# A change to a kernel

A Trainium2 kernel in Tile for eight cores. Each change is traced through the code before it is run; then its result is given, and at the end why.

## The inputs

From the reference program:

~~~python
D_MODEL = 1024
BATCH = 1
SEQ = 512
DEPTH = 2
GRID_W = 64
CTX_LEN = 256
D_FF = ((8 * D_MODEL // 3 + 255) // 256) * 256
HALF_STEP = 0.5
N_MOD = 9
RMS_EPS = 1e-6
NEG_INF = -1e30
CONV_CH = D_MODEL // 4
CONV_K = 3
POOL_CH = D_MODEL // 4
POOL_WINDOWS = (2, 4, 8, 16)
POOL_GROUP = POOL_CH // 4
NA_HEAD_DIM = 64
NA_CH = D_MODEL // 2
NA_HEADS = NA_CH // NA_HEAD_DIM
NA_KH_MAX = 8
NA_KW = 16
NA_QC = 16
NA_KB = NA_QC + NA_KW - 1
D_MIX = CONV_CH + POOL_CH + NA_CH
OFF_B = CONV_CH
OFF_C = 2 * CONV_CH
OFF_P = 3 * CONV_CH
OFF_Q = 3 * CONV_CH + POOL_CH
OFF_K = OFF_Q + NA_CH
OFF_V = OFF_K + NA_CH
D_IN = OFF_V + NA_CH
kernel_name = 'hybrid_conv_pool_neighbourhood_macaron_dit'
_drawn_inputs = setup_float32
def setup_float32(seed: int = 0) -> dict:
    key = jax.random.key(0)
    ks = jax.random.split(key, 16)
    f32 = jnp.float32
    nrm = lambda k, shape, s: jax.random.normal(k, shape, f32) * s
    return {
        'x': nrm(ks[0], (BATCH, SEQ, D_MODEL), 1.0),
        'c': nrm(ks[1], (BATCH, D_MODEL), 1.0),
        'ctx': nrm(ks[2], (BATCH, CTX_LEN, D_MODEL), 1.0),
        'c_ctx': nrm(ks[3], (D_MODEL,), 1.0),
        'w_mod': nrm(ks[4], (DEPTH, D_MODEL, N_MOD * D_MODEL), 0.5 * D_MODEL ** -0.5),
        'b_mod': nrm(ks[5], (DEPTH, N_MOD * D_MODEL), 0.01),
        'norm_g': 1.0 + nrm(ks[6], (DEPTH, 3, D_MODEL), 0.02),
        'ffn_w_in': nrm(ks[7], (DEPTH, 2, D_MODEL, 2 * D_FF), D_MODEL ** -0.5),
        'ffn_w_out': nrm(ks[8], (DEPTH, 2, D_FF, D_MODEL), D_FF ** -0.5),
        'w_in': nrm(ks[9], (DEPTH, D_MODEL, D_IN), D_MODEL ** -0.5),
        'conv_w': nrm(ks[10], (DEPTH, CONV_K, CONV_CH), CONV_K ** -0.5),
        'pool_w': nrm(ks[11], (DEPTH, len(POOL_WINDOWS), POOL_GROUP, POOL_GROUP), POOL_GROUP ** -0.5),
        'pool_scale': 1.0 + nrm(ks[12], (DEPTH, POOL_CH), 0.1),
        'rpb': nrm(ks[13], (DEPTH, NA_HEADS, 2 * NA_KH_MAX - 1, 2 * NA_KW - 1), 0.1),
        'w_out': nrm(ks[14], (DEPTH, D_MIX, D_MODEL), D_MIX ** -0.5),
        'final_g': 1.0 + nrm(ks[15], (D_MODEL,), 0.02),
    }
def setup_float32(seed=0):
    import zlib
    import numpy as np
    out = dict(_drawn_inputs(seed))
    spreads = {}
    factors = {'b_mod': 3.664, 'norm_g': 4.777, 'pool_scale': 10.053, 'rpb': 55.624, 'final_g': 8.216}
    for name, (base, spread) in spreads.items():
        noise = np.random.default_rng([zlib.crc32(name.encode()), seed]).standard_normal(out[name].shape)
        drawn = base * np.exp(spread * noise) if base else spread * noise
        out[name] = __import__('jax').numpy.asarray(drawn.astype(out[name].dtype))
    for name, factor in factors.items():
        out[name] = (out[name] * factor).astype(out[name].dtype)
    return out
def setup_inputs():
    return {k: jnp.asarray(v).astype(jnp.bfloat16) for k, v in setup_float32(0).items()}
~~~

## The kernel

This version passes the check below.

~~~python
import ml_dtypes
import numpy as np
import concourse.bass as bass
from concourse import mybir
BF = mybir.dt.bfloat16
F32 = mybir.dt.float32
I32 = mybir.dt.int32
ACT = mybir.ActivationFunctionType
ALU = mybir.AluOpType
AXL = mybir.AxisListType
R8 = ("core_a", "core_b", "hbm")
D = 1024
FF = 352
KT = ((0, 128), (128, 128), (256, 96))
EPS = 1e-6
NEG = -1e30
MAGIC = 0x5F3759DF
BLOCKS = ((0, 1), (0, 1, 2), (1, 2, 3), (2, 3))
OFF_Q, OFF_K, OFF_V = 1024, 1536, 2048
GROUPS = [list(range(8))]
def input_shard_spec():
    return {
        "x": (None, R8, None),
        "ctx": (None, R8, None),
        "ffn_w_out": (None, None, R8, None),
        "conv_w": (None, None, R8),
        "rpb": (None, R8, None, None),
        "pool_w": (None, ("core_a", "core_b"), "hbm", None),
        "pool_scale": (None, ("core_a", "core_b")),
    }
def pool_matrix(n, w):
    t = np.arange(n)
    left = w // 2
    lo = np.clip(t - left, 0, n)
    hi = np.clip(t + w - left, 0, n)
    tp = t[:, None]
    m = ((tp >= lo) & (tp < hi)) / (hi - lo)[None, :]
    return m - np.eye(n)
def tables():
    bf = ml_dtypes.bfloat16
    r, c = np.meshgrid(np.arange(8), np.arange(16), indexing="ij")
    tok = np.stack([(r * 64 + b * 16 + c).reshape(-1) for b in range(4)])
    r2, c2 = np.meshgrid(np.arange(8), np.arange(32), indexing="ij")
    tok_out = np.concatenate([(r2 * 64 + s * 32 + c2).reshape(-1) for s in range(2)])
    px, pc = [], []
    for w in (2, 4, 8, 16):
        m = pool_matrix(512, w)
        px.append(np.stack([m[tok[b]][:, tok_out] for b in range(4)], axis=1))
        m = pool_matrix(256, w)
        pc.append(np.stack([m[:128], m[128:]], axis=1))
    pool = np.concatenate(
        [np.stack(px).reshape(4, 128, 2048), np.stack(pc).reshape(4, 128, 512)], axis=2
    )
    mask = np.zeros((128, 10, 16), np.float32)
    cq = 15 - (np.arange(128) % 16)
    n = 0
    for j, blocks in enumerate(BLOCKS):
        q = 16 * j + cq
        start = np.clip(q - 8, 0, 48)
        for b in blocks:
            k = 16 * b + np.arange(16)
            ok = (k[None] >= start[:, None]) & (k[None] < start[:, None] + 16)
            mask[:, n] = np.where(ok, 0.0, NEG)
            n += 1
    eye = np.eye(128)
    hi = float(np.float32(EPS * D / 64).astype(bf))
    eps = np.full((128, 32), EPS * D / 64 - hi)
    eps[:64] = hi
    const = np.concatenate([eye, np.full((128, 128), 1 / D), eps, eye[::-1], mask.reshape(128, 160)], axis=1)
    return pool.astype(bf), const.astype(bf)
class Kernel:
    def __init__(self, tc, ins, outs):
        self.tc, self.nc, self.ins, self.out = tc, tc.nc, ins, outs[0]
        self.sem_next = 0
    def send(self, dst, src, **pattern):
        cc = self.cc
        sem = cc.sems[self.sem_next]
        self.sem_next += 1
        inc = cc.remote_dma_broadcast_einops(dst[:], src[:], remote_sem=sem, **pattern)
        cc.wait_inc(sem, inc, acquire=[dst[:]])
    def no_dep(self, later, earlier):
        for a in later:
            for b in earlier:
                self.tc.declare_no_dep(a.ins, b.ins, reason="disjoint parts of one PSUM tile")
    def gather(self, dst, src):
        self.send(dst, src, repeat="R p f -> S p R f")
    def alltoall(self, dst, src):
        self.send(dst, src, rearrange="R p S f -> S p R f")
    def load(self, out, in_, eng=None, after=None):
        d = (eng or self.nc.sync).dma_start(out=out, in_=in_)
        if after is not None:
            self.tc.add_manual_dep(
                d.ins, after.ins.name,
                mybir.DependencyInfo(mybir.DependencyClass.Sync, mybir.DependencyReason.DATA),
                reason="paced load")
        return d
    def plan(self, key, cost, out, in_):
        self.queue.append((key, cost, out, in_))
    def pop(self, budget):
        self.credit = min(self.credit + budget, 2.4) if budget else 0.0
        while self.queue and self.credit >= self.queue[0][1] - 0.3:
            self.credit -= self.pop1()
    def pop1(self):
        key, cost, out, in_ = self.queue.pop(0)
        self.load(out, in_, after=self.mark)
        return cost
    def need(self, key):
        while any(q[0] == key for q in self.queue):
            self.pop1()
    def modulation(self, wm, ntile, bias, land, name):
        nc = self.nc
        ps = self.pss.tile([128, 16, 2], F32, name="ps_mod", tag="S")
        for t in range(ntile):
            for j in range(8):
                nc.tensor.matmul(
                    ps[:, t, :], lhsT=wm[:, j, t * 128 : (t + 1) * 128], rhs=self.sc[:, j],
                    start=(j == 0), stop=(j == 7),
                )
        mine = self.res.tile([128, ntile * 2], F32, name=f"mod_{name}")
        self.mark = nc.vector.tensor_tensor(
            mine[:].rearrange("p (t v) -> p t v", v=2), ps[:, :ntile, :],
            bias[:].unsqueeze(2).to_broadcast([128, ntile, 2]), ALU.add,
        )
        self.gather(land, mine)
    v3 = staticmethod(lambda ap: ap.rearrange("p (m t) -> p m t", t=32))
    @staticmethod
    def per_m(ap):
        return ap.unsqueeze(2).to_broadcast([128, 8, 32])
    def square(self, s):
        sq = self.tmp.tile([128, 256], BF, name="sq")
        self.nc.scalar.activation(sq[:], self.x[s][:], ACT.Square)
        self.sq[s] = sq
    def mean_square(self, ss, s):
        nc, sq = self.nc, self.sq[s]
        nc.tensor.matmul(ss, lhsT=self.ones, rhs=self.eps, start=True, stop=False)
        for m in range(8):
            nc.tensor.matmul(ss, lhsT=self.ones, rhs=sq[:, m * 32 : (m + 1) * 32], start=False, stop=(m == 7))
    def rsqrt(self, ss, n, mid=None):
        nc = self.nc
        y = self.tmp.tile([128, 96], F32, name="rs0")
        nc.vector.tensor_scalar(y[:, :n].bitcast(I32), ss.bitcast(I32), -0.5, float(MAGIC), ALU.mult, ALU.add)
        if mid:
            mid()
        for it in range(2):
            a = self.tmp.tile([128, 96], F32, name="rsa")
            nc.vector.scalar_tensor_tensor(a[:, :n], y[:, :n], -0.5, y[:, :n], ALU.mult, ALU.mult)
            b = self.tmp.tile([128, 96], F32, name="rsb")
            nc.vector.tensor_tensor(b[:, :n], a[:, :n], ss, ALU.mult)
            y2 = self.tmp.tile([128, 96], F32, name=f"rs{it + 1}")
            nc.vector.scalar_tensor_tensor(y2[:, :n], b[:, :n], 1.5, y[:, :n], ALU.add, ALU.mult)
            y = y2
        return y
    def rstd(self, s, mid=None):
        ss = self.pss.tile([128, 32], F32, name="ps_ss", tag="S")
        self.mean_square(ss[:], s)
        return self.rsqrt(ss[:], 32, mid)[:, :32].unsqueeze(1).to_broadcast([128, 8, 32])
    def b1(self, s, part=3):
        nc, land, x = self.nc, self.yland[s], self.x[s]
        if part & 1:
            t1 = self.tmp.tile([128, 4, 256], BF, name="t1")
            nc.vector.tensor_tensor(t1[:], land[:, 0:4, :], land[:, 4:8, :], ALU.add)
            t2 = self.t2 = self.tmp.tile([128, 2, 256], BF, name="t2")
            nc.vector.tensor_tensor(t2[:], t1[:, 0:2, :], t1[:, 2:4, :], ALU.add)
        if part & 2:
            t2 = self.t2
            t3 = self.tmp.tile([128, 256], F32, name="t3", bufs=1)
            nc.vector.tensor_tensor(t3[:], t2[:, 0, :], t2[:, 1, :], ALU.add)
            nc.vector.tensor_tensor(x[:], x[:], t3[:], ALU.add)
    def b1_pe(self, s):
        nc, land, x = self.nc, self.yland[s], self.x[s]
        ps = self.psy.tile([128, 256], F32, name="ps_sum", tag="Y")
        for r in range(8):
            nc.tensor.matmul(ps[:], lhsT=self.ident, rhs=land[:, r, :], start=(r == 0), stop=(r == 7))
        nc.vector.tensor_tensor(x[:], x[:], ps[:], ALU.add)
        self.square(s)
    def b2(self, s, l, n, eng=None, mid=None):
        nc, x, v3 = self.nc, self.x[s], self.v3
        xs = self.tmp.tile([128, 256], F32, name="xs")
        (eng or nc.gpsimd).tensor_tensor(v3(xs[:]), v3(x[:]), self.per_m(self.G[l, n, s]), ALU.mult)
        rb = self.rstd(s, mid)
        hs = self.tmp.tile([128, 256], F32, name="hs")
        nc.vector.tensor_tensor(v3(hs[:]), v3(xs[:]), rb, ALU.mult)
        h = self.tmp.tile([128, 256], BF, name=f"h{s}")
        nc.vector.tensor_tensor(v3(h[:]), v3(hs[:]), self.per_m(self.shift[l, n, s]), ALU.add)
        self.gather(self.hland[s], h)
    def b2_ss(self, s):
        ss = self.pss.tile([128, 32], F32, name="ps_ss", tag="S")
        self.mean_square(ss[:], s)
        ms = self.ms[s] = self.tmp.tile([128, 32], F32, name="ms")
        self.nc.vector.tensor_copy(ms[:], ss[:])
    def pool_norm(self, s, g):
        x, v3, pool = self.x[s], self.v3, self.nc.gpsimd
        ms = self.ms[s]
        new = lambda name: self.tmp.tile([128, 32], F32, name=name, bufs=1)
        xs = self.tmp.tile([128, 256], F32, name="xs")
        pool.tensor_tensor(v3(xs[:]), v3(x[:]), self.per_m(g), ALU.mult)
        y = new("pr0")
        pool.tensor_scalar(y[:].bitcast(I32), ms[:].bitcast(I32), -0.5, float(MAGIC), ALU.mult, ALU.add)
        for it in range(2):
            a, b, c, y2 = new("pra"), new("prb"), new("prc"), new(f"pr{it + 1}")
            pool.tensor_tensor(a[:], y[:], y[:], ALU.mult)
            pool.tensor_tensor(b[:], a[:], ms[:], ALU.mult)
            pool.tensor_scalar(c[:], b[:], -0.5, 1.5, ALU.mult, ALU.add)
            pool.tensor_tensor(y2[:], c[:], y[:], ALU.mult)
            y = y2
        return xs, y[:].unsqueeze(1).to_broadcast([128, 8, 32])
    def b2_pool(self, s, l, n):
        v3, pool = self.v3, self.nc.gpsimd
        xs, rb = self.pool_norm(s, self.G[l, n, s])
        hs = self.tmp.tile([128, 256], F32, name="hs")
        pool.tensor_tensor(v3(hs[:]), v3(xs[:]), rb, ALU.mult)
        h = self.tmp.tile([128, 256], BF, name=f"h{s}")
        pool.tensor_tensor(v3(h[:]), v3(hs[:]), self.per_m(self.shift[l, n, s]), ALU.add)
        self.gather(self.hland[s], h)
    def y_store(self, y, ps, mp, i, gate, eng):
        dst = y[:].rearrange("p S (m t) -> p m S t", t=32)[:, 2 * mp + i]
        src = ps[:, i, :].rearrange("p (S t) -> p S t", t=32)
        sc = gate[:, 2 * mp + i : 2 * mp + i + 1]
        if eng:
            self.mark = self.nc.vector.tensor_scalar(dst, src, sc, None, ALU.mult)
        else:
            self.mark = self.nc.scalar.activation(dst, src, ACT.Copy, scale=sc)
        return self.mark
    def ffn(self, s, l, n, vec=(), loads=(1.1, 1.1, 1.1, 1.1)):
        nc = self.nc
        w1, w2 = self.w1[l, n], self.w2[l, n]
        gate = self.gate[l, 2 * n, s]
        land = self.hland[s][:].rearrange("p R (m t) -> p R m t", t=32)
        g = self.gpool.tile([128, 3, 256], BF, name="g")
        for kt, (o, sz) in enumerate(KT):
            ps = self.psa.tile([128, 2, 256], F32, name="ps_ab", tag="A")
            for half in range(2):
                for m in range(8):
                    c0 = half * FF + o
                    nc.tensor.matmul(ps[:sz, half, :], lhsT=w1[:, m, c0 : c0 + sz], rhs=land[:, :, m, :], start=(m == 0), stop=(m == 7))
            th = self.tmp.tile([128, 256], F32, name="th")
            self.mark = nc.scalar.activation(th[:sz, :], ps[:sz, 0, :], ACT.Tanh, scale=0.5)
            u = self.tmp.tile([128, 256], F32, name="u")
            nc.vector.scalar_tensor_tensor(u[:sz, :], th[:sz, :], 1.0, ps[:sz, 0, :], ALU.add, ALU.mult)
            nc.vector.tensor_tensor(g[:sz, kt, :], u[:sz, :], ps[:sz, 1, :], ALU.mult)
            self.pop(loads[kt])
            yield
        def mm(ps, i, m, kt):
            sz = KT[kt][1]
            return nc.tensor.matmul(ps[:, i, :], lhsT=w2[:sz, kt, m * 128 : (m + 1) * 128], rhs=g[:sz, kt, :],
                             start=(i == 0 and kt == 0), stop=(i == 1 and kt == 2))
        y = self.ypool.tile([128, 8, 256], BF, name=f"y{s}", tag="y", bufs=2)
        late = self.pss.tile([128, 4, 256], F32, name="ps_y2", tag="S")
        pss = [self.psy.tile([128, 2, 256], F32, name="ps_y", tag="Y")[:] for _ in range(2)] + [late[:, 0:2], late[:, 2:4]]
        for mp in range(3):
            for i in range(2):
                for kt in range(2):
                    mm(pss[mp], i, 2 * mp + i, kt)
        for mp in range(4):
            mms = [mm(pss[mp], i, 2 * mp + i, kt) for i in range(2) for kt in ((2,) if mp < 3 else range(3))]
            if mp == 3:
                self.no_dep(mms, stores)
            stores = [self.y_store(y, pss[mp], mp, i, gate, 2 * mp + i in vec) for i in range(2)]
            if mp == 1:
                yield
        self.alltoall(self.yland[s], y)
        self.pop(loads[3])
        yield
    def token_major(self, s, engs):
        land = self.hland[s][:].rearrange("p R (m t) -> p R m t", t=32)
        hb = self.gpool.tile([128, 8, 2, 128], BF, name="hb", bufs=2)
        for b in range(2):
            src = land[:, 4 * b : 4 * b + 4] if s == 2 else land[:, :, :, 16 * b : 16 * b + 16]
            engs[b].tensor_copy(hb[:, :, b, :].rearrange("p m (r c) -> p r m c", c=32 if s == 2 else 16), src)
        return hb
    def project(self, s, l, kv_only=False):
        nc = self.nc
        w = self.win[l]
        land = self.hland[s][:].rearrange("p R (m t) -> p R m t", t=32)
        hb = self.hb.pop(s, None) or self.token_major(s, (nc.vector, nc.gpsimd))
        ps = self.psa.tile([128, 2, 256], F32, name="ps_in", tag="A")
        for m in range(8):
            nc.tensor.matmul(ps[:, 0, :], lhsT=w[:, m, 0:128], rhs=land[:, :, m, :], start=(m == 0), stop=(m == 7))
        nc.vector.tensor_copy(self.k[s][0:64, :], ps[64:128, 0, :])
        if not kv_only:
            if s == 2:
                nc.scalar.activation(self.q[s][0:64, :], ps[0:64, 0, :], ACT.Copy, scale=0.125)
            else:
                nc.scalar.activation(
                    self.q[s][0:64, :].rearrange("p (b r c) -> p r b c", b=2, c=16),
                    ps[0:64, 0, :].rearrange("p (r b c) -> p r b c", b=2, c=16), ACT.Copy, scale=0.125)
        yield
        def gates():
            ps = self.psa.tile([128, 2, 256], F32, name="ps_in", tag="A")
            for m in range(8):
                nc.tensor.matmul(ps[:96, 1, :], lhsT=w[:, m, 128:224], rhs=land[:, :, m, :], start=(m == 0), stop=(m == 7))
            cs = self.tmp.tile([32, 256], F32, name="cs")
            nc.scalar.activation(cs[:], ps[64:96, 1, :], ACT.Copy)
            if s == 2:
                bt, ut = self.bC[:], self.uC[:, 1:257]
            else:
                bt = self.bX[:].rearrange("p (r c) -> p r c", c=64)[:, :, 32 * s : 32 * s + 32]
                ut = self.uX[:, 1:513].rearrange("p (r c) -> p r c", c=64)[:, :, 32 * s : 32 * s + 32]
            v = (lambda ap: ap) if s == 2 else (lambda ap: ap.rearrange("p (r c) -> p r c", c=32))
            nc.scalar.activation(bt, v(ps[32:64, 1, :]), ACT.Copy)
            nc.vector.tensor_tensor(ut, v(ps[0:32, 1, :]), v(cs[:]), ALU.mult)
        def values():
            pv = self.psy.tile([128, 2, 96], F32, name="ps_vp", tag="Y")
            for b in range(2):
                for m in range(8):
                    nc.tensor.matmul(pv[:, b, :], lhsT=hb[:, m, b, :], rhs=w[:, m, 224:320], start=(m == 0), stop=(m == 7))
            self.mark = nc.scalar.activation(self.vp[s][:], pv[:], ACT.Copy)
            self.pop(1.5)
        for f in (values,) if kv_only else (values, gates) if s == 1 else (gates, values):
            f()
            yield
    def conv(self, l, u, b, n, dst):
        nc = self.nc
        ps = self.psy.tile([128, 512], F32, name="ps_cv", tag="Y")
        for t in range(3):
            nc.tensor.matmul(ps[:32, :n], lhsT=self.cdiag[l][:, t * 32 : (t + 1) * 32], rhs=u[:, t : t + n], start=(t == 0), stop=(t == 2))
        for o, v in dst:
            nc.vector.tensor_tensor(o, v(ps[:32, :n]), v(b[:]), ALU.mult)
    def conv_x(self, l):
        nat = lambda s: (lambda ap: ap.rearrange("p (r c) -> p r c", c=64)[:, :, 32 * s : 32 * s + 32])
        self.conv(l, self.uX, self.bX, 512, [
            (self.mix[s][96:128, :].rearrange("p (r c) -> p r c", c=32), nat(s)) for s in range(2)])
    def soft_a(self, S, L):
        nc = self.nc
        mx = self.tmp.tile([128, 1], F32, name="mx")
        nc.vector.tensor_reduce(mx[:], S[:, :L], AXL.X, ALU.max, negate=True)
        p = self.tmp.tile([128, 640], BF, name="p")
        sm = self.tmp.tile([128, 1], F32, name="sm")
        nc.scalar.activation(p[:, :L], S[:, :L], ACT.Exp, bias=mx[:], accum_out=sm[:])
        return p, sm, L
    def soft_b(self, st):
        nc = self.nc
        p, sm, L = st
        ri = self.tmp.tile([128, 1], F32, name="ri")
        nc.vector.reciprocal(ri[:], sm[:])
        pn = self.tmp.tile([128, 640], BF, name="pn")
        nc.vector.tensor_scalar(pn[:, :L], p[:, :L], ri[:], None, ALU.mult)
        return pn
    def transpose_p(self, pn, nt):
        nc = self.nc
        tp = self.psa.tile([128, 5, 128], BF, name="ps_t", tag="A")
        for i in range(nt):
            nc.tensor.transpose(tp[:, i, :], pn[:, i * 128 : (i + 1) * 128], self.ident)
        pt = self.tmp.tile([128, 5, 128], BF, name="pt")
        h = nt // 2
        nc.scalar.activation(pt[:, :h, :], tp[:, :h, :], ACT.Copy)
        nc.vector.tensor_copy(pt[:, h:nt, :], tp[:, h:nt, :])
        return pt
    def values(self, out_ps, pt, values):
        for i, v in enumerate(values):
            self.nc.tensor.matmul(out_ps, lhsT=v, rhs=pt[:, i, :], start=(i == 0), stop=(i == len(values) - 1))
    def c_scores(self):
        S = self.pss.tile([128, 2, 512], F32, name="ps_S", tag="S")
        for b in range(2):
            self.nc.tensor.matmul(S[:, b, 0:256], lhsT=self.q[2][:, b * 128 : (b + 1) * 128], rhs=self.k[2][:], start=True, stop=True)
        st = [self.soft_a(S[:, b, :], 256) for b in range(2)]
        return st
    def c_transposes(self, st):
        return [self.transpose_p(pn, 2) for pn in st]
    def c_mix(self, pts):
        nc, mix = self.nc, self.mix[2]
        pp = self.psy.tile([128, 256], F32, name="ps_pool", tag="Y")
        for b in range(2):
            nc.tensor.matmul(pp[:96, :], lhsT=self.vp[2][:, b, :], rhs=self.ptab[:, 2048 + b * 256 : 2048 + (b + 1) * 256], start=(b == 0), stop=(b == 1))
        nc.scalar.activation(mix[64:96, :], pp[64:96, :], ACT.Copy)
        ops = self.psy.tile([128, 2, 128], F32, name="ps_o", tag="Y")
        for b in range(2):
            self.values(ops[:96, b, :], pts[b], [self.vp[2][:, i, :] for i in range(2)])
        nc.scalar.activation(mix[0:64, :], ops[0:64, :, :].rearrange("p b q -> p (b q)"), ACT.Copy)
    def mix_out(self, s, l, vec=True):
        nc, gate = self.nc, self.gate[l, 1, s]
        y = self.ypool.tile([128, 8, 256], BF, name=f"y{s}", tag="y", bufs=2)
        for mp in range(4):
            pool, tag = ((self.psy, "Y"), (self.psa, "A"))[mp % 2]
            ps = pool.tile([128, 2, 256], F32, name="ps_yo", tag=tag)
            for i in range(2):
                m = 2 * mp + i
                nc.tensor.matmul(ps[:, i, :], lhsT=self.wo[l][:, m * 128 : (m + 1) * 128], rhs=self.mix[s][:], start=True, stop=True)
            for i in range(2):
                self.y_store(y, ps, mp, i, gate, i and vec)
        self.alltoall(self.yland[s], y)
        self.pop(2.0)
    def x_scores(self, l, j):
        nc, bias, blocks = self.nc, self.bias[l], BLOCKS[j]
        off = 128 * sum(len(b) for b in BLOCKS[:j])
        sj, bj = divmod(j, 2)
        L = 128 * len(blocks)
        S = self.pss.tile([128, 2, 512], F32, name="ps_S", tag="S")
        Sf = S[:].rearrange("p a b -> p (a b)")
        q = self.q[sj][:, 128 * bj : 128 * bj + 128]
        nc.tensor.matmul(Sf[:, 0:L], lhsT=self.anti, rhs=bias[:, off : off + L], start=True, stop=False)
        col = 0
        for st in range(2):
            bs = [b - 2 * st for b in blocks if b // 2 == st]
            if not bs:
                continue
            k4 = self.k[st][:].rearrange("p (r b c) -> p b r c", b=2, c=16)[:, bs[0] : bs[-1] + 1]
            w = 128 * len(bs)
            nc.tensor.matmul(Sf[:, col : col + w], lhsT=q, rhs=k4, start=False, stop=(blocks[-1] == bs[-1] + 2 * st))
            col += w
        if L == 256:
            nc.tensor.matmul(Sf[:, 256:512], lhsT=q, rhs=self.k[2][:], start=True, stop=True)
        else:
            nc.tensor.matmul(Sf[:, 384:512], lhsT=q, rhs=self.k[2][:, 0:128], start=True, stop=True)
            nc.tensor.matmul(Sf[:, 512:640], lhsT=q, rhs=self.k[2][:, 128:256], start=True, stop=True)
        return self.soft_a(Sf, L + 256)
    def x_values(self, j, pn):
        blocks = BLOCKS[j]
        sj, bj = divmod(j, 2)
        vals = [self.vp[b // 2][:, b % 2, :] for b in blocks] + [self.vp[2][:, i, :] for i in range(2)]
        pt = self.transpose_p(pn, len(vals))
        self.pop(1.0)
        ops = self.psy.tile([128, 128], F32, name="ps_o", tag="Y")
        self.values(ops[:96, :], pt, vals)
        mv = self.mix[sj][0:64, :].rearrange("p (r c) -> p r c", c=32)[:, :, 16 * bj : 16 * bj + 16]
        self.nc.scalar.activation(mv, ops[0:64, :].rearrange("p (r c) -> p r c", c=16), ACT.Copy)
    def x_pool(self, s):
        nc = self.nc
        pp = self.psy.tile([128, 256], F32, name="ps_pool", tag="Y")
        for b in range(4):
            nc.tensor.matmul(pp[:96, :], lhsT=self.vp[b // 2][:, b % 2, :], rhs=self.ptab[:, b * 512 + s * 256 : b * 512 + (s + 1) * 256], start=(b == 0), stop=(b == 3))
        nc.scalar.activation(self.mix[s][64:96, :], pp[64:96, :], ACT.Copy)
    def load_ffn(self, l, n):
        ins, res, pid = self.ins, self.res, self.pid
        key = f"ffn{l}{n}"
        w1 = self.w1[l, n] = res.tile([128, 8, 2 * FF], BF, name=f"w1_{l}{n}", tag="wmB" if (l, n) == (1, 1) else f"w1_{l}{n}")
        w2 = self.w2[l, n] = res.tile([128, 3, D], BF, name=f"w2_{l}{n}")
        src = ins["ffn_w_in"][l, n].rearrange("(m p) f -> p m f", p=128)
        for half in range(2):
            for mh in range(2):
                self.plan(key, 1.05, w1[:, 4 * mh : 4 * mh + 4, half * FF : (half + 1) * FF],
                          src[:, 4 * mh : 4 * mh + 4, bass.ds(pid * FF + half * 2816, FF)])
        for k in range(2):
            self.plan(key, 0.8, w2[:, k, :], ins["ffn_w_out"][l, n, 128 * k : 128 * k + 128, :])
        self.plan(key, 0.6, w2[:96, 2, :], ins["ffn_w_out"][l, n, 256:352, :])
    def load_win(self, l):
        ins, pid = self.ins, self.pid
        w = self.win[l] = self.res.tile([128, 8, 320], BF, name=f"win{l}")
        src = ins["w_in"][l].rearrange("(m p) f -> p m f", p=128)
        for c0, n, o in ((0, 64, OFF_Q), (64, 64, OFF_K), (128, 32, 0), (160, 32, 256), (192, 32, 512), (224, 64, OFF_V), (288, 32, 768)):
            self.plan(f"win{l}", n / 90, w[:, :, c0 : c0 + n], src[:, :, bass.ds(pid * n + o, n)])
    def load_mixer(self, l):
        nc, ins, res, pid = self.nc, self.ins, self.res, self.pid
        key = f"mix{l}"
        wo = self.wo[l] = res.tile([128, D], BF, name=f"wo{l}")
        pw = res.tile([64, 32], BF, name=f"pw{l}")
        wp = res.tile([64, D], BF, name=f"wp{l}", tag="wp")
        psc = res.tile([64, 1], BF, name=f"psc{l}")
        cwb = res.tile([32, 3], BF, name=f"cwb{l}")
        cd = self.cdiag[l] = res.tile([32, 96], BF, name=f"cdiag{l}")
        self.plan(key, 0.9, pw[:], ins["pool_w"][l, 0].rearrange("c o -> o c"))
        self.plan(key, 0.4, wp[:], ins["w_out"][l, bass.ds(self.grp * 64 + 256, 64), :])
        self.plan(key, 0.4, wo[0:64, :], ins["w_out"][l, bass.ds(pid * 64 + 512, 64), :])
        self.plan(key, 0.2, wo[96:128, :], ins["w_out"][l, bass.ds(pid * 32, 32), :])
        self.plan(key, 0.2, psc[:], ins["pool_scale"][l].unsqueeze(1))
        self.plan(key, 0.2, cwb[:], ins["conv_w"][l].rearrange("k c -> c k"))
        def fold():
            self.need(key)
            for t in range(3):
                nc.vector.tensor_tensor(cd[:, t * 32 : (t + 1) * 32], self.ident[0:32, 0:32], cwb[:, t : t + 1].to_broadcast([32, 32]), ALU.mult)
            psf = res.tile([64, 1], F32, name=f"pscf{l}")
            nc.scalar.activation(psf[:], psc[:], ACT.Copy)
            ps = res.tile([64, 32], BF, name=f"pws{l}")
            nc.scalar.activation(ps[:], pw[:], ACT.Copy, scale=psf[:])
            pp = self.pss.tile([128, 2, 512], F32, name="ps_wp", tag="S")
            for hf in range(2):
                nc.tensor.matmul(pp[0:32, hf, :], lhsT=ps[:], rhs=wp[:, hf * 512 : (hf + 1) * 512], start=True, stop=True)
            nc.scalar.activation(wo[64:96, :], pp[0:32].rearrange("p h f -> p (h f)"), ACT.Copy)
        self.fold[l] = fold
    def load_bias(self, l):
        nc, res = self.nc, self.res
        key = f"bias{l}"
        raw = res.tile([128, 8, 48], BF, name=f"rawb{l}", tag="rawb")
        toe = nc.dram_tensor(f"rpb_toe{l}", [16, 15 * 48], BF)
        self.plan(key, 0.4, toe[:, :].rearrange("c (a z) -> c a z", z=48),
                  bass.AP(self.rpb_pad.tensor, 48 + l * 465, [[1, 16], [31, 15], [1, 48]]))
        self.plan(key, 0.4, raw[:].rearrange("p i z -> p (i z)"), bass.AP(toe[:, :].tensor, 0, [[48, 8], [720, 16], [1, 384]]))
        bias = self.bias[l] = res.tile([128, 1280], BF, name=f"bias{l}", tag="late" if l else "bias0")
        def build():
            self.need(key)
            n = 0
            for j, blocks in enumerate(BLOCKS):
                for b in blocks:
                    nc.vector.tensor_tensor(
                        bias[:, n * 128 : (n + 1) * 128].rearrange("p (i k) -> p i k", k=16),
                        raw[:, :, 16 * (b - j + 1) : 16 * (b - j + 2)],
                        self.mask[:, n, :].unsqueeze(1).to_broadcast([128, 8, 16]), ALU.add)
                    n += 1
        self.build_bias[l] = build
    def run(self):
        tc = self.tc
        engines = {mybir.EngineType.PE, mybir.EngineType.Activation, mybir.EngineType.DVE, mybir.EngineType.SP, mybir.EngineType.Pool}
        with (
            tc.sbuf_pool(name="res", bufs=1) as self.res,
            tc.sbuf_pool(name="tmp", bufs=2) as self.tmp,
            tc.sbuf_pool(name="gp", bufs=2) as self.gpool,
            tc.sbuf_pool(name="yp", bufs=1) as self.ypool,
            tc.psum_pool(name="psa", bufs=2) as self.psa,
            tc.psum_pool(name="psy", bufs=2) as self.psy,
            tc.psum_pool(name="pss", bufs=2) as self.pss,
            tc.manual_schedule(engines=engines),
        ):
            self.body()
    def load_wmod(self, i):
        l, base, n = self.spans[i]
        ins, pid, res = self.ins, self.pid, self.res
        wm = res.tile([128, 8, n * 128], BF, name=f"wm{i}", tag="wmA" if i == 0 else "wmB")
        src = ins["w_mod"][l].rearrange("(p j) f -> p j f", j=8)
        step = 4 if i == 0 else 2
        for j in range(0, 8, step):
            self.plan(f"wm{i}", 0.1 * n * step, wm[:, j : j + step, :], src[:, j : j + step, bass.ds(pid * (n * 128) + base, n * 128)])
        bm = res.tile([128, n], BF, name=f"bm{i}")
        self.plan(f"wm{i}", 0.2, bm[:], ins["b_mod"][l, bass.ds(pid * (n * 128) + base, n * 128)].rearrange("(t p) -> p t", p=128))
        self.wms.append((wm, bm))
    def use_mod(self, i):
        nc, res = self.nc, self.res
        l = self.spans[i][0]
        v = self.mland[i][:].rearrange("p r (t v) -> p (r t) v", v=2)
        for a, n in enumerate({0: [0], 1: [1, 2], 2: [0, 1, 2]}[i]):
            b = 24 * a
            g1 = res.tile([128, 2, 8], F32, name=f"G{l}{n}")
            ga = res.tile([128, 2, 8], F32, name=f"ga{l}{n}")
            for vec in (1, 0):
                nc.vector.scalar_tensor_tensor(g1[:, vec, :], v[:, b + 8 : b + 16, vec], 1.0, self.ng[:, 3 * l + n, :], ALU.add, ALU.mult)
            for vec in (1, 0):
                nc.vector.tensor_scalar(ga[:, vec, :], v[:, b + 16 : b + 24, vec], 1.0 if n == 1 else 0.25, None, ALU.mult)
            for s in range(3):
                self.G[l, n, s] = g1[:, s // 2, :]
                self.shift[l, n, s] = v[:, b : b + 8, s // 2]
                self.gate[l, n, s] = ga[:, s // 2, :]
    @staticmethod
    def weave(gen, acts=None):
        for i, _ in enumerate(gen, 1):
            for a in (acts or {}).get(i, ()):
                a()
    def body(self):
        tc, nc, ins, res = self.tc, self.nc, self.ins, self.res
        ptab, const = tables()
        const_d = nc.inline_tensor(const)
        ptab_d = nc.inline_tensor(ptab)
        self.w1, self.w2, self.win, self.wo, self.cdiag, self.bias = {}, {}, {}, {}, {}, {}
        self.G, self.shift, self.gate, self.sq, self.fold, self.build_bias = {}, {}, {}, {}, {}, {}
        self.credit, self.queue, self.mark, self.wms, self.ms, self.hb = 0.0, [], None, [], {}, {}
        self.spans = ((0, 0, 3), (0, 3072, 6), (1, 0, 9))
        pid = self.pid = nc.sync.partition_id()
        self.grp = pid // 2
        hland = self.hland = [res.tile([128, 8, 256], BF, name=f"hland{s}") for s in range(3)]
        yland = self.yland = [res.tile([128, 8, 256], BF, name=f"yland{s}") for s in range(3)]
        mland = self.mland = [res.tile([128, 8, 2 * n], F32, name=f"mland{n}") for n in (3, 6, 9)]
        fland = [yland[2], hland[2]]
        cc = res.tile([128, 2, 8], BF, name="cc")
        self.load(cc[:, 0, :], ins["c"][0].rearrange("(p j) -> p j", j=8), nc.scalar)
        self.load(cc[:, 1, :], ins["c_ctx"].rearrange("(p j) -> p j", j=8), nc.scalar)
        xin = res.tile([64, D], BF, name="xin", tag="wp")
        ctxin = res.tile([32, D], BF, name="ctxin", tag="rawb")
        cst = self.cst = res.tile([128, 576], BF, name="cst")
        gin = res.tile([56, 128], BF, name="gin")
        self.load(cst[:, 0:288], const_d[:, 0:288], nc.scalar)
        self.load(ctxin[:], ins["ctx"][0], nc.scalar)
        self.load_wmod(0)
        self.need("wm0")
        self.load(xin[:], ins["x"][0])
        self.load(gin[0:48, :], ins["norm_g"].rearrange("l n (m p) -> (l n m) p", p=128))
        self.load(gin[48:56, :], ins["final_g"].rearrange("(m p) -> m p", p=128))
        self.load(cst[:, 288:576], const_d[:, 288:576])
        self.load_ffn(0, 0)
        self.pop(1.0)
        self.ident, self.ones, self.eps, self.anti = cst[:, 0:128], cst[:, 128:256], cst[:, 256:288], cst[:, 288:416]
        self.mask = cst[:, 416:576].rearrange("p (n k) -> p n k", k=16)
        self.q = [res.tile([128, 256], BF, name=f"q{s}") for s in range(3)]
        self.k = [res.tile([128, 256], BF, name=f"k{s}") for s in range(3)]
        self.vp = [res.tile([128, 2, 96], BF, name=f"vp{s}") for s in range(3)]
        self.mix = [res.tile([128, 256], BF, name=f"mix{s}") for s in range(3)]
        self.uX = res.tile([32, 514], BF, name="uX")
        self.uC = res.tile([32, 258], BF, name="uC")
        self.bX = res.tile([32, 512], F32, name="bX")
        self.bC = res.tile([32, 256], F32, name="bC")
        zp = res.tile([1, 128], BF, name="zp")
        nc.vector.memset(zp[:], 0.0)
        for s in range(3):
            nc.vector.memset(self.q[s][:], 0.0)
            nc.vector.memset(self.k[s][:], 0.0)
        nc.vector.memset(self.uX[:], 0.0)
        nc.vector.memset(self.uC[:], 0.0)
        th = res.tile([128, 16], F32, name="cth")
        ccf = cc[:].rearrange("p v j -> p (v j)")
        nc.scalar.activation(th[:], ccf, ACT.Tanh, scale=0.5)
        sc2 = res.tile([128, 16], F32, name="sc2")
        nc.vector.scalar_tensor_tensor(sc2[:], th[:], 1.0, ccf, ALU.add, ALU.mult)
        sc = res.tile([128, 2, 8], BF, name="sc")
        nc.vector.tensor_scalar(sc[:].rearrange("p v j -> p (v j)"), sc2[:], 0.5, None, ALU.mult)
        self.sc = sc[:].rearrange("p v j -> p j v")
        self.x = [res.tile([128, 256], F32, name=f"x{s}") for s in range(3)]
        v3 = self.v3
        tp = self.psa.tile([128, 8, 32], BF, name="ps_x", tag="A")
        for m in range(8):
            nc.tensor.transpose(tp[:, m, :], ctxin[:, m * 128 : (m + 1) * 128], self.ident[0:32, 0:32])
        nc.vector.tensor_copy(v3(self.x[2][:]), tp[:])
        self.square(2)
        tp = self.psa.tile([128, 8, 64], BF, name="ps_x", tag="A")
        for m in range(8):
            nc.tensor.transpose(tp[:, m, :], xin[:, m * 128 : (m + 1) * 128], self.ident[0:64, 0:64])
        for s in range(2):
            nc.scalar.activation(v3(self.x[s][:]), tp[:, :, s * 32 : (s + 1) * 32], ACT.Copy)
            self.square(s)
        ssc = self.pss.tile([128, 32], F32, name="ps_ss", tag="S")
        self.mean_square(ssc[:], 2)
        ngf = res.tile([128, 7, 8], F32, name="ngf")
        self.ng = ngf[:]
        xr3 = res.tile([128, 3, 256], F32, name="xr3", tag="late")
        xr = [xr3[:, s, :] for s in range(3)]
        with tc.collective(
            replica_groups=GROUPS,
            shared_outs=[t[:] for t in (*hland, *yland, *mland)],
            sems=38,
        ) as self.cc:
            wms, weave, ffn, b1, b2 = self.wms, self.weave, self.ffn, self.b1, self.b2
            def with_mod():
                self.modulation(wms[0][0], 3, wms[0][1], mland[0], "a")
                gt = self.psa.tile([128, 56], BF, name="ps_g", tag="A")
                nc.tensor.transpose(gt[:], gin[:], self.ident[0:56, 0:56])
                nc.vector.tensor_copy(ngf[:].rearrange("p n m -> p (n m)"), gt[:])
            rs = self.rsqrt(ssc[:], 32, with_mod)
            ssx = self.pss.tile([128, 64], F32, name="ps_ssx", tag="S")
            for s in range(2):
                self.mean_square(ssx[:, 32 * s : 32 * s + 32], s)
            nc.vector.tensor_tensor(v3(xr[2]), v3(self.x[2][:]), rs[:, :32].unsqueeze(1).to_broadcast([128, 8, 32]), ALU.mult)
            self.pop(2.0)
            self.load_wmod(1)
            rpb_pad = nc.dram_tensor("rpb_pad", [1, 1088], BF)
            self.rpb_pad = rpb_pad[:, :]
            self.plan("pad", 0.2, rpb_pad[:, 64:994], ins["rpb"].rearrange("l h a b -> h (l a b)"))
            self.plan("pad", 0.1, rpb_pad[:, 0:64], zp[:, 0:64])
            self.plan("pad", 0.1, rpb_pad[:, 994:1088], zp[:, 0:94])
            self.load_bias(0)
            self.load_mixer(0)
            self.load_win(0)
            self.ptab = res.tile([128, 2560], BF, name="ptab")
            for o in (2048, 0, 1024):
                n = min(1024, 2560 - o)
                self.plan("ptab", n / 1024, self.ptab[:, o : o + n], ptab_d[bass.ds(self.grp, 1), :, o : o + n].rearrange("a p f -> p (a f)"))
            self.load_ffn(0, 1)
            self.use_mod(0)
            for s in (2, 0, 1):
                if s == 0:
                    rs = self.rsqrt(ssx[:], 64)
                    for i in range(2):
                        nc.vector.tensor_tensor(v3(xr[i]), v3(self.x[i][:]), rs[:, 32 * i : 32 * i + 32].unsqueeze(1).to_broadcast([128, 8, 32]), ALU.mult)
                hs = self.tmp.tile([128, 256], F32, name="hs")
                nc.vector.tensor_tensor(v3(hs[:]), v3(xr[s]), self.per_m(self.G[0, 0, s]), ALU.mult)
                h = self.tmp.tile([128, 256], BF, name=f"h{s}")
                self.mark = nc.vector.tensor_tensor(v3(h[:]), v3(hs[:]), self.per_m(self.shift[0, 0, s]), ALU.add)
                self.gather(hland[s], h)
                if s == 2:
                    self.pop(1.0)
            self.need("ffn00")
            def mod(i, name):
                self.need(f"wm{i}")
                self.modulation(wms[i][0], self.spans[i][2], wms[i][1], mland[i], name)
            A = lambda f, *a: (lambda: f(*a))
            def slack(s, l, n, extra=()):
                e = dict(extra)
                return {
                    2: [A(b1, s, 1), *e.get(2, ())],
                    3: [*e.get(3, ()), A(b1, s, 2), A(self.square, s)],
                    4: e.get(4, ()),
                    5: [A(self.b2_ss, s), *e.get(5, ()), A(self.b2_pool, s, l, n)],
                }
            sq, fold, bias = self.square, self.fold, self.build_bias
            self.warm(8)
            weave(ffn(2, 0, 0, (), (2.2, 2.2, 1.2, 0.0)))
            weave(ffn(0, 0, 0, (), (2.0, 2.0, 2.0, 1.2)), slack(2, 0, 1, {2: [A(mod, 1, "b")], 4: [bias[0]], 5: [A(self.use_mod, 1)]}))
            self.load_wmod(2)
            self.load_mixer(1)
            self.load_ffn(1, 0)
            self.load_win(1)
            self.load_bias(1)
            self.need("win0")
            weave(ffn(1, 0, 0, (5, 7), (1.1, 1.1, 0.0, 0.0)), {1: [fold[0], A(b1, 0)], 2: [A(sq, 0)], 3: [A(b2, 0, 0, 1)], 4: [A(self.hbc)]})
            st = {}
            def sa(l, j):
                st[j] = self.x_scores(l, j)
            def nb(j):
                st[j] = self.soft_b(st[j])
            def tv(j):
                self.x_values(j, st[j])
            self.need("ptab")
            pe = self.b1_pe
            weave(self.project(2, 0), {2: [lambda: st.update(c=self.c_scores())]})
            weave(self.project(0, 0), {
                1: [lambda: self.conv(0, self.uC, self.bC, 256, [(self.mix[2][96:128, :], lambda ap: ap)]),
                    lambda: st.update(c=[self.soft_b(t) for t in st["c"]])],
                2: [lambda: st.update(c=self.c_transposes(st["c"])), A(pe, 1)],
                3: [A(b2, 1, 0, 1)]})
            self.c_mix(st["c"])
            self.mix_out(2, 0, False)
            sa(0, 0)
            nb(0)
            self.warm(8)
            self.mixer_x(0, sa, nb, tv, [A(pe, 2)], [A(b2, 2, 0, 2)], [A(pe, 0)], True)
            self.need("ffn01")
            weave(ffn(2, 0, 1), {1: [A(b2, 0, 0, 2)], 3: [A(b1, 1), A(sq, 1)], 5: [A(self.b2_ss, 1), A(self.b2_pool, 1, 0, 2)]})
            weave(ffn(0, 0, 1), slack(2, 1, 0, {2: [A(mod, 2, "c")], 5: [A(self.use_mod, 2)]}))
            self.load_ffn(1, 1)
            self.need("ffn10")
            weave(ffn(1, 0, 1), slack(0, 1, 0))
            weave(ffn(2, 1, 0), slack(1, 1, 0, {3: [fold[1]]}))
            weave(ffn(0, 1, 0), slack(2, 1, 1, {3: [bias[1]]}))
            weave(ffn(1, 1, 0, (5, 7), (1.1, 1.1, 0.0, 0.0)), {1: [A(b1, 0)], 2: [A(sq, 0)], 3: [A(b2, 0, 1, 1)], 4: [A(self.hbc)]})
            weave(self.project(2, 1, True))
            weave(self.project(0, 1), {2: [A(pe, 1)], 3: [A(sa, 1, 0), A(b2, 1, 1, 1, None, A(nb, 0))]})
            self.warm(8)
            self.mixer_x(1, sa, nb, tv, [], [], [A(pe, 0), A(b2, 0, 1, 2, nc.vector)], False)
            self.need("ffn11")
            pe(1)
            self.warm(6)
            weave(ffn(0, 1, 1), {1: [A(b2, 1, 1, 2)]})
            weave(ffn(1, 1, 1, (1, 3, 5, 7)), {2: [A(b1, 0, 1)], 3: [A(b1, 0, 2), A(sq, 0)]})
            self.final_pool(0)
            b1(1)
            sq(1)
            self.final(1)
        ov = self.out[0].rearrange("(r s t) (a f) -> s a t r f", r=8, s=2, a=4)
        for s in range(2):
            for a in range(4):
                (nc.sync, nc.scalar)[a % 2].dma_start(out=ov[s, a], in_=fland[s][32 * a : 32 * a + 32, :, :])
    def warm(self, n):
        ps = self.psa.tile([128, 512], F32, name="ps_w", tag="A")
        for _ in range(n):
            self.nc.tensor.matmul(ps[:], lhsT=self.ones, rhs=self.cst[:, 0:512], start=True, stop=True)
    def hbc(self):
        self.hb[2] = self.token_major(2, (self.nc.gpsimd, self.nc.gpsimd))
    def mixer_x(self, l, sa, nb, tv, first, second, after, vec):
        do = lambda acts: [a() for a in acts]
        self.weave(self.project(1, l), {1: [lambda: sa(l, 1), lambda: sa(l, 2)], 2: [lambda: nb(1), lambda: tv(0)]})
        self.x_pool(0)
        tv(1)
        self.conv_x(l)
        self.mix_out(0, l)
        sa(l, 3)
        do(first)
        nb(2)
        self.x_pool(1)
        tv(2)
        nb(3)
        do(second)
        tv(3)
        self.mix_out(1, l, vec)
        do(after)
    def final(self, s):
        nc, v3 = self.nc, self.v3
        xs = self.tmp.tile([128, 256], F32, name="xs")
        nc.vector.tensor_tensor(v3(xs[:]), v3(self.x[s][:]), self.per_m(self.ng[:, 6, :]), ALU.mult)
        self.final_out(s, xs, self.rstd(s), nc.vector)
    def final_pool(self, s):
        self.b2_ss(s)
        xs, rb = self.pool_norm(s, self.ng[:, 6, :])
        self.final_out(s, xs, rb, self.nc.gpsimd)
    def final_out(self, s, xs, rb, eng):
        nc = self.nc
        oc = self.tmp.tile([128, 2, 4, 32], BF, name="finc")
        rv = rb.rearrange("p (a h) t -> p h a t", h=2)
        xv = xs[:].rearrange("p (a h t) -> p h a t", h=2, t=32)
        for h in range(2):
            eng.tensor_tensor(oc[:, h], xv[:, h], rv[:, h], ALU.mult)
        tp = self.psa.tile([128, 2, 128], BF, name="ps_f", tag="A")
        for h in range(2):
            nc.tensor.transpose(tp[:, h, :], oc[:, h].rearrange("p a t -> p (a t)"), self.ident)
        ot = self.tmp.tile([128, 256], BF, name="fint")
        nc.scalar.activation(ot[:], tp[:].rearrange("p h f -> p (h f)"), ACT.Copy)
        self.gather((self.yland[2], self.hland[2])[s], ot)
def kernel(tc, ins, outs):
    Kernel(tc, ins, outs).run()
~~~

## The check

Each version is built for the chip and then run in the instruction-level simulator with its race detector on. The run must end, and the outputs must be finite and agree with the reference within bounds. A version can fail by a data race, a semaphore race, a deadlock, NaN or inf, wrong values, a read of memory that it has not written, or a refusal by the build. The simulator fills memory that was never written with NaN and refuses most reads of bytes that still belong to an earlier tile. Tile gives a tile its slot at its first write; tiles of one tag take their slots in the order in which the code first writes them, while other ready work may be reordered; a deadlock over slots is found when the kernel is built.

## Change 1, to the kernel above

~~~diff
--- before.py
+++ after.py
@@ -81,7 +81,7 @@
     def no_dep(self, later, earlier):
         for a in later:
             for b in earlier:
-                self.tc.declare_no_dep(a.ins, b.ins, reason="disjoint parts of one PSUM tile")
+                self.tc.declare_no_dep(a.ins, b.ins, reason="disjoint parts of one tile")
     def gather(self, dst, src):
         self.send(dst, src, repeat="R p f -> S p R f")
     def alltoall(self, dst, src):
@@ -213,6 +213,7 @@
         pool.tensor_tensor(v3(h[:]), v3(hs[:]), self.per_m(self.shift[l, n, s]), ALU.add)
         self.gather(self.hland[s], h)
     def y_store(self, y, ps, mp, i, gate, eng):
+        eng = bool(eng)
         dst = y[:].rearrange("p S (m t) -> p m S t", t=32)[:, 2 * mp + i]
         src = ps[:, i, :].rearrange("p (S t) -> p S t", t=32)
         sc = gate[:, 2 * mp + i : 2 * mp + i + 1]
@@ -220,6 +221,10 @@
             self.mark = self.nc.vector.tensor_scalar(dst, src, sc, None, ALU.mult)
         else:
             self.mark = self.nc.scalar.activation(dst, src, ACT.Copy, scale=sc)
+        for other, e in self.stored.setdefault(id(y), []):
+            if e != eng:
+                self.no_dep([self.mark], [other])
+        self.stored[id(y)].append((self.mark, eng))
         return self.mark
     def ffn(self, s, l, n, vec=(), loads=(1.1, 1.1, 1.1, 1.1)):
         nc = self.nc
@@ -258,6 +263,7 @@
             stores = [self.y_store(y, pss[mp], mp, i, gate, 2 * mp + i in vec) for i in range(2)]
             if mp == 1:
                 yield
+        self.stored.clear()
         self.alltoall(self.yland[s], y)
         self.pop(loads[3])
         yield
@@ -378,6 +384,7 @@
                 nc.tensor.matmul(ps[:, i, :], lhsT=self.wo[l][:, m * 128 : (m + 1) * 128], rhs=self.mix[s][:], start=True, stop=True)
             for i in range(2):
                 self.y_store(y, ps, mp, i, gate, i and vec)
+        self.stored.clear()
         self.alltoall(self.yland[s], y)
         self.pop(2.0)
     def x_scores(self, l, j):
@@ -540,7 +547,7 @@
         ptab_d = nc.inline_tensor(ptab)
         self.w1, self.w2, self.win, self.wo, self.cdiag, self.bias = {}, {}, {}, {}, {}, {}
         self.G, self.shift, self.gate, self.sq, self.fold, self.build_bias = {}, {}, {}, {}, {}, {}
-        self.credit, self.queue, self.mark, self.wms, self.ms, self.hb = 0.0, [], None, [], {}, {}
+        self.stored, self.credit, self.queue, self.mark, self.wms, self.ms, self.hb = {}, 0.0, [], None, [], {}, {}
         self.spans = ((0, 0, 3), (0, 3072, 6), (1, 0, 9))
         pid = self.pid = nc.sync.partition_id()
         self.grp = pid // 2
@@ -676,7 +683,7 @@
             self.load_win(1)
             self.load_bias(1)
             self.need("win0")
-            weave(ffn(1, 0, 0, (5, 7), (1.1, 1.1, 0.0, 0.0)), {1: [fold[0], A(b1, 0)], 2: [A(sq, 0)], 3: [A(b2, 0, 0, 1)], 4: [A(self.hbc)]})
+            weave(ffn(1, 0, 0, (6, 7), (1.1, 1.1, 0.0, 0.0)), {1: [fold[0], A(b1, 0)], 2: [A(sq, 0)], 3: [A(b2, 0, 0, 1)], 4: [A(self.hbc)]})
             st = {}
             def sa(l, j):
                 st[j] = self.x_scores(l, j)
@@ -706,7 +713,7 @@
             weave(ffn(1, 0, 1), slack(0, 1, 0))
             weave(ffn(2, 1, 0), slack(1, 1, 0, {3: [fold[1]]}))
             weave(ffn(0, 1, 0), slack(2, 1, 1, {3: [bias[1]]}))
-            weave(ffn(1, 1, 0, (5, 7), (1.1, 1.1, 0.0, 0.0)), {1: [A(b1, 0)], 2: [A(sq, 0)], 3: [A(b2, 0, 1, 1)], 4: [A(self.hbc)]})
+            weave(ffn(1, 1, 0, (6, 7), (1.1, 1.1, 0.0, 0.0)), {1: [A(b1, 0)], 2: [A(sq, 0)], 3: [A(b2, 0, 1, 1)], 4: [A(self.hbc)]})
             weave(self.project(2, 1, True))
             weave(self.project(0, 1), {2: [A(pe, 1)], 3: [A(sa, 1, 0), A(b2, 1, 1, 1, None, A(nb, 0))]})
             self.warm(8)
~~~

### Trace

1. The diff, hunk by hunk.
- `no_dep`: only the reason string changes.
- `y_store`: `eng = bool(eng)`. Each store is declared independent of every earlier store into the same `y` made by the other engine. This touches SBUF `y` (tag "y", bufs=2, [128, 8, 256] bf16) and the PSUM tiles the stores read (tags "Y", "A", "S").
- `ffn` and `mix_out`: `self.stored.clear()` before `alltoall`.
- `body`: `self.stored = {}`.
- `ffn(1, 0, 0)` and `ffn(1, 1, 0)`: `vec` goes from (5, 7) to (6, 7).

2. Bookkeeping. The tuple has seven names and seven values: `{}, 0.0, [], None, [], {}, {}`. In `mix_out`, `i and vec` gives 0 for i=0 and `vec` for i=1, which `bool` turns into False and `vec`. Could a stale `id(y)` survive? Both callers clear after their last store. The only yield between stores in `ffn` is `if mp == 1: yield`, the fourth one. The actions at key 4 are `bias[0]` and `hbc`, and neither calls `y_store`. The lists stay per call.

3. SBUF side, `dst`. `y[:].rearrange("p S (m t) -> p m S t", t=32)[:, 2*mp+i]` selects, for each S in 0..7, elements S·256 + m·32 to +32. In bytes that is S·512 + m·64 to +64. For m=0 it is 0–64, 512–576 and so on, and for m=7 it is 448–512 and so on. Different m never overlap, so the writes into `y` are disjoint. The `alltoall` reading `y` receives no declaration and still follows all eight stores.

4. PSUM side, `src = ps[:, i, :]`. A [128, 2, 256] F32 tile is 2·256·4 = 2048 bytes per partition, exactly one bank. i=0 is bytes 0–1023 and i=1 is bytes 1024–2047, both over all 128 partitions, so all four quadrants. The Trainium skill, "PSUM — Partial Sum Buffer", states that two engines on one bank × quadrant collide, reads against reads included and at disjoint columns too. A ScalarE store and a VectorE store of the same `mp` therefore need an order. Tile serializes such a same-bank pair of two engines by a dependency between those two instructions, and the new lines declare that very pair independent. The question for each call is whether the same `mp` uses two engines.

5. `ffn` calls in program order.
- `ffn(2, 0, 0, ())` and `ffn(0, 0, 0, ())`: all stores are on ScalarE, `e != eng` is never true, and nothing is declared.
- `ffn(1, 0, 0, (6, 7))`: `pss` = [Y tile, Y tile, `late[:, 0:2]`, `late[:, 2:4]`]. `late` is 4·256·4 = 4096 bytes, two banks, with mp=2 in the first and mp=3 in the second. m=0..5 go to ScalarE (mp 0, 1, 2) and m=6, 7 go to VectorE (mp 3). The VectorE stores are freed from six ScalarE stores, which read the two Y banks and the first bank of `late`. VectorE reads only the second bank. The banks differ, and step 3 shows the `y` bytes differ. The existing `self.no_dep(mms, stores)` frees the mp=3 matmuls, in the second bank, from the m=4, 5 stores in the first. Each VectorE store keeps its wait on its own matmuls. The change from (5, 7) to (6, 7) closes this call, and `ffn(1, 1, 0, (6, 7))` is the same.

6. Operands of the moved stores. m=6 becomes `tensor_scalar(dst, src, sc, None, ALU.mult)`, with one PSUM tensor input, the F32 pointer scalar `gate[:, 6:7]` and a bf16 SBUF output. That is legal on VectorE. m=5 becomes an `ACT.Copy` with `scale=sc` in F32 from SBUF. `gate` is written in `use_mod` before these calls. No new tile is added, so there is no space sum.

7. `mix_out` calls. The first, `self.mix_out(2, 0, False)`, is all ScalarE and declares nothing. The next is `self.mix_out(0, l)` inside `mixer_x(0, ...)`, with the default `vec=True`.
- mp=0: `ps` comes from `psy` tag "Y", one bank. Two matmuls write `ps[:, 0, :]` and `ps[:, 1, :]`. Store i=0 is a ScalarE read of bytes 0–1023 and is listed as (A0, False). Store i=1 is a VectorE read of bytes 1024–2047. It finds (A0, False) with `e != eng` and calls `self.no_dep([self.mark], [other])`.
- mp=1: `psa` tag "A", one bank. A1 is freed from V0, which reads another bank, so that is harmless. V1 is freed from A0 and from A1, and A1 reads the same bank.
- mp=3: V3 is freed from A0..A3, and A3 shares its bank.

8. Does anything else order A0 and V0? Both matmuls are issued before either store, and both write the bank the stores read. A0 and V0 therefore each become ready once the second matmul is done, and then they start on separate engines. V0's other inputs are `gate[l, 1, s]`, written long before, and the `y` slot, whose release A0 needs equally. Its neighbour before it on VectorE is the pair of `tensor_tensor` calls in `conv_x`, which depend on the conv matmuls and `bX`. These were issued before A0 and cannot depend on it. Nothing on VectorE between them and V0 waits on A0. No semaphore path runs from A0 to V0, nor from V0 to A0. The pair is an unordered ScalarE read and VectorE read of one bank in all four quadrants. The body of `declare_no_dep` is not printed. The printed call names the two instructions and limits the declaration to no particular tile.

9. PSUM values in `mix_out`. The second `start=True` clears the written-bits of the bank but not the data, and nothing accumulates afterwards. The change leaves the arithmetic as it was.

10. Remaining places with the pattern of step 7.
- `mix_out(1, 0, True)` and `mix_out(0, 1)` each have four mixed banks. `mix_out(1, 1, False)` has none.
- `ffn(1, 1, 1, (1, 3, 5, 7))` was left untouched. Even m goes to ScalarE and odd m to VectorE, so every `mp` mixes engines in one bank. At mp=0 the kt=2 matmuls for i=0 and i=1 are both issued before the stores, which gives the same unordered pair.

11. Could a deadlock or a semaphore race come first? Removing edges adds no cycle, the slot order of tags "Y", "A", "S" and "y" is unchanged, and the number of `send` calls against `sems=38` is the same.

12. Weighing. The SBUF writes are disjoint (step 3) and the two edited `ffn` calls are safe by bank (step 5). The declaration also applies to pairs that share a PSUM bank. The first is A0 and V0 in `mix_out(0, 0)`, followed by eleven more pairs in `mix_out` and four in the last `ffn`. The missing order is structural and holds on every schedule. Wrong values would only follow from a collision, so they rank below it. A pass would require the bank ordering to survive the declaration, or the read-against-read pair to go unflagged. The forecast is a PSUM bank conflict between ScalarE and VectorE, first met in `mix_out(0, 0)`.

Verdict before the run: it fails with a data race (chance of passing: 25 in 100).

### Result

The version failed with a data race.

~~~text
concourse.bass_interp.WorkerRaceCondition: Worker process crashed during simulation: 1 (exit code 1), 2 (exit code 1), 3 (exit code 1), 4 (exit code 1), 5 (exit code 1), 6 (exit code 1), 7 (exit code 1), 8 (exit code 1)
Worker 1 raised bass_rust.PsumBankConflict: PSUM bank conflict (core 0): DVE READ(ps_yo_1240) and the earlier Activation READ(ps_yo_1240) both use PSUM bank 3, partitions 0-31, and nothing orders them: the earlier instruction is Activation instruction #82 and engine DVE is only synchronized with Activation instructions through #81. Two engines may not access one 2048-byte PSUM bank within the same 32-partition quadrant at the same time, reads included and whether or not their bytes overlap (here partitions 0-127 on Activation and 0-127 on DVE): the bank is one single-ported RAM per partition a [cut]
Prior Instruction I-1243 : ACT Activation wait:S[PE_88]>=544 out=[dt.bfloat16@y0_1239_set:[[2048, 128], [256, 8], [1, 32]]] in=[dt.float32@ps_yo_1240_set:[[512, 128], [1, 256]], 0, dt.float32@ga01_681_set:[[16, 128], [1, 1]], 0] func=ActivationFunctionType.Copy  update:S[Activation_88]++1 layer=timed_kernel
Current Instruction I-1244 : DVE TensorScalarPtr wait:S[PE_88]>=544 out=[dt.bfloat16@y0_1239_set+32:[[2048, 128], [256, 8], [1, 32]]] in=[dt.float32@ps_yo_1240_set+256:[[512, 128], [1, 256]], dt.float32@ga01_681_set+1:[[16, 128], [1, 1]]] op0=AluOpType.mult reverse0=False op1=AluOpType.bypass reverse1=False apply_transpose=False is_tensor_scalar_addr=False is_scalar_tensor_tensor=False is_tensor_tensor_scan=False negate_second_output=False  update:S[DVE_88]++1 layer=timed_kernel
Prior Instruction Traceback:
File "kernel.py"
~~~

## Trying a fix

Steps 7 and 8 found it: I-1243 is A0, Activation's instruction #82, and I-1244 is V0 on DVE, synchronized only through #81, both reading ps_yo_1240 in bank 3. A repair can keep equal-`mp` pairs ordered; `y_store` covers step 10's places too.

~~~diff
--- before.py
+++ after.py
@@ -222,8 +222,8 @@
         else:
             self.mark = self.nc.scalar.activation(dst, src, ACT.Copy, scale=sc)
-        for other, e in self.stored.setdefault(id(y), []):
-            if e != eng:
+        for other, e, at in self.stored.setdefault(id(y), []):
+            if e != eng and at != mp:
                 self.no_dep([self.mark], [other])
-        self.stored[id(y)].append((self.mark, eng))
+        self.stored[id(y)].append((self.mark, eng, mp))
         return self.mark
     def ffn(self, s, l, n, vec=(), loads=(1.1, 1.1, 1.1, 1.1)):
~~~

Each `mp` owns one 2048-byte bank, so `at != mp` leaves every same-bank pair its dependency, in `mix_out` and in the last `ffn`. Pairs still freed read different banks and write disjoint 64-byte runs of `y`. The remaining risk is the send: if `alltoall` formerly reached some stores only through the removed edges, a race on `y` would now show. Separate waits on both engines are more likely, so a pass is expected. Chance of passing: 87 in 100.

The patched version passed the check.

The run confirms that the patched version builds and passes; it was not run on a chip. The patch cures the fault: every same-`mp` pair keeps its dependency, in `mix_out` and in the last `ffn` alike, while stores of different `mp` stay declared independent, as the change intended. Only the overlap within one bank is given up, which was never allowed. No other `y_store` call needs mending. The send raised no race on `y`.

## Why change 1 failed

The deciding rule is in the Trainium skill, "PSUM — Partial Sum Buffer", and the message states it too: two engines may not use one bank × quadrant at once, reads and disjoint columns included. The kernel before the change had the same engine split in `mix_out`, protected by Tile's dependency between the two stores.

A chip would be harmed when the reads overlap (not run): that page reports `PSUM_COLLISION`, status 1004, and mostly wrong data for colliding readers.

The trace in hindsight. Steps 7 and 8 decided it, and both hold. The counts of step 10 hold as well: three mixed `mix_out` calls of four banks give 12 same-bank pairs, and the last `ffn` gives 4. Step 8 rested on the unprinted body of `declare_no_dep`. The result settles both doubts of step 12: the declaration also drops the bank ordering, as I-1244 waits on PE alone, and a read-against-read pair is flagged. The failing run stopped before the later pairs; the patched version keeps them ordered by the same condition and passed.

To carry over. When `declare_no_dep` frees two instructions on different engines because their SBUF outputs are disjoint, check their PSUM operands as well. If both access one 2 KiB bank in a common quadrant, reads included, something must still order the pair, or, where both only read the bank, both must run on one of ScalarE and VectorE.
